# A change to a kernel

A Trainium2 kernel in raw Bass. Each change is traced through the code before it is run; then its result is given, and at the end why.

## The inputs

From the reference program:

~~~python
D_MODEL = 1024
BATCH = 1
SEQ = 256
DEPTH = 1
GRID_W = 64
CTX_LEN = 256
EPS = 1e-6
MLSTM_HEADS = 4
MLSTM_DH = 128
MLSTM_W = MLSTM_HEADS * MLSTM_DH
MLSTM_GATES = 2 * 2 * MLSTM_HEADS
MLSTM_CHUNK = 128
ATTN_Q_HEADS = 8
ATTN_KV_HEADS = 2
ATTN_GROUP = ATTN_Q_HEADS // ATTN_KV_HEADS
ATTN_DH = 64
ATTN_Q_W = ATTN_Q_HEADS * ATTN_DH
ATTN_KV_W = ATTN_KV_HEADS * ATTN_DH
WINDOW = 128
ATTN_BLOCK = 128
ROPE_BASE = 10000.0
ROPE_AXIS_FREQS = ATTN_DH // 4
N_BRANCH = 2
IN_SIZES = (MLSTM_W, MLSTM_W, MLSTM_W, MLSTM_W, MLSTM_GATES,
            ATTN_Q_W, ATTN_KV_W, ATTN_KV_W, N_BRANCH * D_MODEL)
D_IN = 4 * MLSTM_W + MLSTM_GATES + ATTN_Q_W + 2 * ATTN_KV_W + N_BRANCH * D_MODEL
PEER_HEADS = 8
PEER_N_KEYS = 128
PEER_N_EXPERTS = PEER_N_KEYS * PEER_N_KEYS
PEER_KEY_DIM = 256
PEER_HALF = PEER_KEY_DIM // 2
PEER_TOPK = 16
PEER_BLOCK = 128
D_MIX = D_MODEL
D_FOURIER = D_MIX // 4
FOURIER_GROUPS = 4
D_FG = D_FOURIER // FOURIER_GROUPS
HEAD_DIM = 64
CONV_WIDTH = 3
def setup_inputs(seed=0):
    out = dict(first_inputs(seed))
    for name, value in second_inputs(seed + 1).items():
        if name != "x":
            out[name + "_2"] = value
    return out
def setup_inputs(seed=0):
    import zlib
    import numpy as np
    out = dict(_drawn_inputs(seed))
    spreads = {}
    factors = {'mlstm_norm_g': 3.467,
     'attn_q_norm_g': 8.0,
     'attn_k_norm_g': 8.0,
     'attn_sink': 8.0,
     'norm1_2': 3.029,
     'norm2_2': 3.413,
     'rpb_2': 8.0,
     'b_rg_2': 64.0,
     'b_re_2': 8.0}
    for name, (base, spread) in spreads.items():
        noise = np.random.default_rng([zlib.crc32(name.encode()), seed]).standard_normal(out[name].shape)
        drawn = base * np.exp(spread * noise) if base else spread * noise
        out[name] = __import__('jax').numpy.asarray(drawn.astype(out[name].dtype))
    for name, factor in factors.items():
        out[name] = (out[name] * factor).astype(out[name].dtype)
    return out
~~~

## The kernel

This version passes the check below. Parts that the changes do not touch are left out, as marked.

~~~python
from contextlib import ExitStack
import numpy as np
import concourse.bass as bass
from concourse import mybir
F32 = mybir.dt.float32
F32R = mybir.dt.float32r
U32 = mybir.dt.uint32
ALU = mybir.AluOpType
ACT = mybir.ActivationFunctionType
X = mybir.AxisListType.X
P = 128
D = 1024
KD = D // P
T = 256
NT = T // P
# ... lines 16 to 19 left out
SLOTS = 4
HEADS = 4
# ... lines 22 to 25 left out
UNITS = NT * AH
RH = 8
TOPK = 16
NKEY = 128
PICKS = RH * TOPK
UNITS_P = NT * RH
SLOTS_P = NT * PICKS
ROWS_IN = 7
# ... lines 34 to 39 left out
QUADS = NE // QUAD
MAX_ROUNDS = T // ROOM
OUT_PARTS = 4
Q_SLABS = 12
# ... lines 44 to 58 stand in the diff
N_SLABS = S_MOE + QUADS * Q_SLABS
CONSTS = {}
_n = 0
for _name, _w in (("ident", P), ("ones", P), ("tri0", P), ("tri1", P), ("seen0", P), ("seen1", P),
                  ("window", NT * T), ("near", DH), ("cos", NT * 32), ("sin", NT * 32), ("iota", P),
                  ("dft_c", NT * T), ("dft_s", NT * T), ("dch_c", P), ("dch_s", P), ("pairs", 2)):
# ... lines 65 to 79 left out
    _n += _w
N_ROW = _n
# ... lines 82 to 90 stand in the diff
        def sb(name, n, dt=F32):
            return ctx.enter_context(nc.sbuf_tensor(name, [P, n], dt))
# ... lines 93 to 95 left out
        big = sb("big", 20080)
        scratch = sb("scratch", 4096)
        xT = sb("xT", KD * T)
        hT = sb("hT", KD * T)
        hcT = sb("hcT", KD * T)
# ... lines 101 to 110 left out
        ps = ctx.enter_context(nc.psum_tensor("ps", [P, 8 * 512], F32))
        def bank(b, n=512, at=0):
            return ps[:, b * 512 + at:b * 512 + at + n]
# ... lines 114 to 122 left out
        def at(t, o, n):
            return t[:, o:o + n]
# ... lines 125 to 136 left out
        gat = at(big, 7184, 64)
        aqN = at(big, 7248, 1024)
        akN = at(big, 8272, 512)
        avN = at(big, 8784, 512)
# ... lines 141 to 151 left out
        probsT = [at(big, 19052, 512), at(big, 19564, 512), at(hcT, 1536, 512)]
        decay = hcT
        logit = [at(hT, 0, 512), at(hT, 512, 512), at(hcT, 512, 512)]
        probs = [at(hT, 1024, 512), at(hT, 1536, 512), at(hcT, 1024, 512)]
        aN = at(big, 0, 1024)
        mT = at(big, 1024, 1024)
        aT = at(big, 2048, 1024)
# ... lines 159 to 167 stand in the diff
        dots = at(big, 16896, SLOTS_P)
        acts = at(big, 17152, SLOTS_P)
        wsel = at(big, 17408, SLOTS_P)
        diag = [at(big, 17664 + i * P, P) for i in range(DIAGS)]
        top1 = at(big, 18176, 2 * TOPK)
        idx1 = at(big, 18208, 2 * TOPK)
        idx1f = at(big, 18240, 2 * TOPK)
        top2 = at(big, 18272, TOPK)
        pos = at(big, 18288, TOPK)
        posab = at(big, 18304, 2 * TOPK)
# ... lines 178 to 185 stand in the diff
        fN = at(big, 5120, 512)
        hcv = at(big, 5632, 512)
# ... lines 188 to 197 left out
        xN = at(big, 0, NT * D)
# ... lines 199 to 211 left out
        i8 = at(big, M0 + 56, 8).bitcast(U32)
# ... lines 213 to 239 left out
        mod_filled = sem("mod_filled")
        mod_stored = sem("mod_stored")
# ... lines 242 to 247 left out
        bank_filled = sem("bank_filled")
        bank_emptied = sem("bank_emptied")
# ... lines 250 to 275 left out
        turn_stored = sem("turn_stored")
# ... lines 277 to 292 left out
        rscores_filled = sem("rscores_filled")
        rscores_stored = sem("rscores_stored")
# ... lines 295 to 298 left out
        rows_loaded = [sem(f"rows_loaded{i}") for i in range(ROWS_IN)]
# ... lines 300 to 330 left out
        dve_step = sem("dve_step")
        act_step = sem("act_step")
# ... lines 333 to 339 stand in the diff
            return (4, 5, 6, 1, 2, 7, 2)[i]
# ... lines 341 to 349 stand in the diff
            def load(n, slot, value):
                if value is not None:
# ... lines 352 to 355 left out
            for dst, src in ((xT, x_t), (hcT, ctx_t), (col, cols), (row, rows), (cst, consts)):
# ... lines 357 to 379 left out
        def _(pool):
            for s in range(SLOTS_P):
# ... lines 382 to 389 stand in the diff
                    out=uv[b], out_offset=None, in_=peer_uv,
                    in_offset=bass.IndirectOffsetOnAxis(ap=idxu[:, s:s + 1], axis=0)).then_inc(rows_loaded[b], 16)
        @block.scalar
        def _(act):
            steps = [0]
            def step(ins):
                steps[0] += 1
                ins.then_inc(act_step, 1)
# ... lines 398 to 400 left out
            def ada_row(n, buf, b=6):
                act.wait_ge(adarow_filled, n + 1)
                nc.scalar.activation(buf, bank(b), ACT.Copy).then_inc(adarow_stored, 1)
            for n in range(ADA_FIRST):
                ada_row(n, big[:, 0:512])
# ... lines 406 to 413 left out
            unit = [0]
            def empty(dst, func=ACT.Copy, scale=1.0, src=None):
                u = unit[0]
                unit[0] += 1
                act.wait_ge(bank_filled, u + 1)
                b = unit_bank(u)
                nc.scalar.activation(dst, bank(b) if src is None else src(b), func,
# ... lines 421 to 440 stand in the diff
            step(nc.scalar.activation(soft, soft, ACT.Exp, scale=-1.0))
            nc.scalar.activation(soft, soft, ACT.Ln, bias=1.0).then_inc(soft_ready, 1)
            for c in range(2):
                act.wait_ge(kT_filled, c + 1)
                nc.scalar.activation(
                    kTl.rearrange("p (h t) -> p h t", h=HEADS)[:, :, c * P:(c + 1) * P],
                    bank(6 + c).rearrange("p (h t) -> p h t", h=HEADS), ACT.Copy).then_inc(kT_stored, 1)
            for c in range(2):
                empty(aqN[:, c * 512:(c + 1) * 512])
            for c in range(2):
                empty(sigO[:, c * 512:(c + 1) * 512], ACT.Sigmoid)
            def merge_gates(c):
                empty(sigG[:, c * 512:(c + 1) * 512], ACT.Sigmoid)
# ... lines 454 to 460 left out
            for n in range(4):
# ... lines 462 to 466 left out
                nc.scalar.activation(pair[n % 2], bank(1 + n % 2), ACT.Copy).then_inc(smatT_stored, 1)
# ... lines 468 to 473 left out
            def turned(n, dst):
                act.wait_ge(turn_filled, n + 1)
                nc.scalar.activation(dst, bank(turn_bank(n)), ACT.Copy).then_inc(turn_stored, 1)
# ... lines 477 to 480 left out
            def attention(blk):
# ... lines 482 to 492 left out
                def store_turned(u):
# ... lines 494 to 496 left out
                    nc.scalar.activation(probsT[u % 3], bank(2 + u % 2), ACT.Copy).then_inc(probsT_stored, 1)
                first = blk * UNITS
                softmax(first)
                for u in range(first, first + UNITS):
                    if u + 1 < first + UNITS:
# ... lines 502 to 508 stand in the diff
            for n in range(2):
                turned(6 + n, aT[:, n * 512:(n + 1) * 512])
# ... lines 511 to 529 stand in the diff
                g = gsel[:, n * TOPK:(n + 1) * TOPK]
                nc.scalar.activation(g, g, ACT.Exp, accum_out=zsum[:, n:n + 1]).then_inc(texp_ready, 1)
            def weigh(s):
                c = slice(s, s + 1)
                act.wait_ge(dot_ready, s + 1)
                step(nc.scalar.activation(acts[:, c], dots[:, c], ACT.Gelu_apprx_tanh))
                step(nc.scalar.activation(wsel[:, c], acts[:, c], ACT.Copy, scale=gsel[:, c]))
                if s >= DIAGS:
                    act.wait_ge(slot_summed, s - DIAGS + 1)
                nc.scalar.activation(diag[s % DIAGS], ident, ACT.Copy, scale=wsel[:, c]).then_inc(diag_made, 1)
            expose(0)
            expose(1)
            for n in range(UNITS_P):
                if n + 2 < UNITS_P:
# ... lines 544 to 550 stand in the diff
            norm(3, hcT, lambda k: modc(1, 0, k, 1))
            norm(4, hT, lambda k: modc(1, 0, k, 0))
            for c in range(4):
                empty(kT2[:, c * 512:(c + 1) * 512])
            for c in range(4):
                empty(vN2[:, c * 512:(c + 1) * 512])
            for c in range(2):
                empty(qT2[:, c * 512:(c + 1) * 512])
            empty(fN)
            empty(hcv)
            for c in range(2):
                empty(gbc[:, c * 512:(c + 1) * 512])
            for n, dst in enumerate((tCS[:, 0:512], tCS[:, 512:1024], foT, catT[:, 0:512])):
                act.wait_ge(four_filled, n + 1)
                nc.scalar.activation(dst, bank(n % 2), ACT.Copy).then_inc(four_stored, 1)
# ... lines 566 to 568 left out
            norm(5, hT, lambda k: modc(1, 3, k, 0))
            for t in range(NT):
# ... lines 571 to 579 left out
            with act.Fori(0, n_rounds) as r:
                with act.Fori(0, QUADS) as q:
# ... lines 582 to 585 left out
                    nc.scalar.activation(xg[:, 512:1024], bank(0), ACT.Copy).then_inc(xg_high, 1)
# ... lines 587 to 589 left out
                    nc.scalar.activation(ye[:, 512:1024], bank(1), ACT.Copy).then_inc(ye_high, 1)
# ... lines 591 to 597 left out
        def _(pe):
            def weights(n, i=None):
                v = 16 * (n // SLOTS + 1)
                pe.wait_ge(slab_loaded[n % SLOTS], v if i is None else i * 16 + v)
                return slab[n % SLOTS]
# ... lines 603 to 605 left out
            def mm(*a, signal=None, **kw):
                ins = nc.tensor.matmul(*a, **kw)
                if signal is not None:
                    ins.then_inc(signal, 1)
                elif spent[0]:
                    ins.then_inc(slab_used, 1)
                    spent[0] = False
            def slab_done():
                assert not spent[0]
                spent[0] = True
            def chain(dst, pairs, signal=None):
                for k, (a, b) in enumerate(pairs):
                    last = k == len(pairs) - 1
                    mm(dst, a, b, start=k == 0, stop=last, signal=signal if last else None)
            pe.wait_ge(cond_ready, 1)
            cnd = conds.rearrange("p (k m c) -> p k m c", k=KD, m=2)
            def ada_rows(w, m, b=6):
                w = w.rearrange("p (k n) -> p k n", k=KD)
                for k in range(KD):
                    j = k % 4
                    mm(ps[32 * j:32 * j + 32, b * 512:(b + 1) * 512], cnd[:, k, m, :], w[:, k, :],
                       start=k < 4, stop=k >= 4, signal=adarow_filled if k == KD - 1 else None)
                slab_done()
            def ada_turn(n, buf, o=7 * 512):
                pe.wait_ge(adarow_stored, n + 1)
                if n:
                    pe.wait_ge(mod_stored, n)
                for j in range(4):
                    mm(ps[:, o + 2 * j:o + 2 * j + 2], buf[:, j * P:(j + 1) * P], const("pairs"), start=True, stop=True,
                       signal=mod_filled if j == 3 else None)
            def norm(i):
                b = norm_bank(i)
                sq = scratch[:, (i % 2) * 2048:(i % 2) * 2048 + 2048]
# ... lines 639 to 642 left out
            ada_rows(weights(ada_slab(0)), 0)
# ... lines 644 to 646 left out
            for n in range(ADA_FIRST):
                if n:
                    ada_rows(weights(ada_slab(n)), 0)
                ada_turn(n, big[:, 0:512])
            pe.wait_ge(mod_stored, ADA_FIRST)
            unit = [0]
# ... lines 653 to 659 stand in the diff
                    chain(bank(unit_bank(u), n, o), pairs, bank_filled if i == len(parts) - 1 else None)
            def by_token(h, t, w, n):
                return [(0, n, [(h[:, k * T + t * P:k * T + (t + 1) * P], w[:, k, 0:n]) for k in range(KD)])]
            def by_feature(h, w, j):
                return [(w[:, k, j * P:(j + 1) * P], h[:, k * T:(k + 1) * T]) for k in range(KD)]
# ... lines 665 to 681 stand in the diff
                for t in range(NT):
                    for o in range(0, 512, T):
                        spare.append((s, o, lambda w, t=t, o=o: [(hT[:, k * T + t * P:k * T + (t + 1) * P],
                                                                  w[:, k, o:o + T]) for k in range(KD)]))
            for s in range(S_MG, S_MG + 4):
                for j in range(4):
                    spare.append((s, (j % 2) * T, lambda w, j=j: by_feature(hT, w, j)))
            spare_at = [0]
            def fill_spare(count):
                for _ in range(count):
# ... lines 692 to 694 left out
                    u = unit[0]
                    if o == 0:
                        if u < UNITS_RING + 2:
                            pe.wait_ge(kT_stored, u - UNITS_RING + 1)
                        else:
                            pe.wait_ge(bank_emptied, u - 1)
                    else:
                        unit[0] += 1
                    chain(bank(unit_bank(u), T, o), pairs(k_view(s)), bank_filled if o else None)
                    if last_of_slab:
                        slab_done()
# ... lines 706 to 711 left out
            for c in range(2):
                for h in range(HEADS):
                    ins = nc.tensor.transpose(bank(6 + c, P, h * P), kN[:, (2 + c) * 512 + h * P:(2 + c) * 512 + (h + 1) * P],
                                              ident)
                ins.then_inc(kT_filled, 1)
# ... lines 717 to 723 left out
            for c in range(2):
                pe.wait_ge(kT_stored, c + 1)
                for h in range(HEADS):
                    o = h * T + c * P
                    ins = nc.tensor.matmul(bank(3 * c, P, h * P), qT[:, o:o + P], kTl[:, o:o + P],
                                           start=True, stop=True)
                ins.then_inc(qk_filled, 1)
            for n in range(6):
# ... lines 732 to 736 left out
                for h in range(HEADS):
                    ins = nc.tensor.matmul(ps[:, 4 * 512 + h * 256:4 * 512 + h * 256 + 129],
                                           pair[n % 2][:, h * P:(h + 1) * P], vA[:, c, h, :], start=True, stop=True)
                ins.then_inc(cloc_filled, 1)
                fill_spare(1)
            pe.wait_ge(bank_emptied, unit[0])
            for n in range(4):
# ... lines 744 to 746 left out
                for h in range(HEADS):
                    o = (2 * d + p) * 512 + h * P
                    ins = nc.tensor.transpose(bank(1 + n % 2, P, h * P), decay[:, o:o + P], ident)
                ins.then_inc(smatT_filled, 1)
# ... lines 751 to 759 left out
                for h in range(HEADS):
                    ins = nc.tensor.matmul(ps[:, 6 * 512 + h * 256:6 * 512 + h * 256 + 129],
                                           pair[n % 2][:, h * P:(h + 1) * P], vA[:, 2 + lc, h, :],
                                           start=True, stop=True)
                ins.then_inc(num_filled, 1)
            pe.wait_ge(num_used, 4)
            fill_spare(8)
            def turn(n, srcs):
                for j, s in enumerate(srcs):
                    ins = nc.tensor.transpose(bank(turn_bank(n), P, j * P), s, ident)
                ins.then_inc(turn_filled, 1)
# ... lines 771 to 776 left out
            def attention(blk):
# ... lines 778 to 787 left out
                def values(c, h):
                    if blk == 0:
                        o = (2, 3, 0, 1)[c] * P
                        return avN[:, o:o + P]
# ... lines 792 to 798 left out
                def turn_probs(u):
# ... lines 800 to 802 left out
                    for c in range(4):
                        ins = nc.tensor.transpose(bank(2 + u % 2, P, c * P), probs[u % 3][:, c * P:(c + 1) * P], ident)
                    ins.then_inc(probsT_filled, 1)
                def apply(u):
# ... lines 807 to 810 left out
                    chain(bank(4 + u % 2, P), [(probsT[u % 3][:, c * P:(c + 1) * P], values(c, h))
                                               for c in range(4)], head_filled)
                def ada_turned(n):
# ... lines 814 to 829 stand in the diff
                    if u > first:
                        apply(u - 1)
# ... lines 832 to 838 stand in the diff
                for n in range(2):
                    turn(4 + 2 * i + n, [src[:, t * 512 + j * P:t * 512 + (j + 1) * P]
                                         for j in (2 * n, 2 * n + 1) for t in range(NT)])
            pe.wait_ge(turn_stored, 8)
            for i, src in enumerate((mT, aT)):
                w = weights(S_BM + i).rearrange("p (k n) -> p k n", k=4)
                for b in range(4):
                    for j in range(2):
                        o = (2 * b + j) * P
                        chain(bank(4 * i + b, T, j * T), [(w[:, k, o:o + P], src[:, k * T:(k + 1) * T]) for k in range(4)],
                              branch_filled if (b, j) == (3, 1) else None)
                slab_done()
            def project_out(s0, src):
                for half in range(2):
                    w = weights(s0 + half).rearrange("p (k n) -> p k n", k=KD)
                    for b in range(2):
                        for j in range(2):
                            chain(bank(2 * half + b, T, j * T), by_feature(src, w, 2 * b + j),
                                  y_filled if b and j else None)
                    slab_done()
            pe.wait_ge(merged_ready, 4)
# ... lines 860 to 907 stand in the diff
            w = k_view(S_K2)
            for j in range(4):
                fill([(0, T, by_feature(hT, w, j)), (T, T, by_feature(hcT, w, j))])
            slab_done()
            w = k_view(S_V2)
            for h, t in ((hT, 0), (hT, 1), (hcT, 0), (hcT, 1)):
                fill(by_token(h, t, w, 512))
            slab_done()
            w = k_view(S_Q2)
            for j in range(0, 4, 2):
                fill([(0, T, by_feature(hT, w, j)), (T, T, by_feature(hT, w, j + 1))])
            slab_done()
            w = k_view(S_FH2)
            fill([(t * T, T, [(hT[:, k * T + t * P:k * T + (t + 1) * P], w[:, k, 0:T]) for k in range(KD)])
                  for t in range(NT)])
            fill([(0, T, by_feature(hT, w, 2)), (T, T, by_feature(hT, w, 3))])
            slab_done()
            w = k_view(S_G2)
            for j in range(0, 4, 2):
                fill([(0, T, by_feature(hT, w, j)), (T, T, by_feature(hT, w, j + 1))])
            slab_done()
            pe.wait_ge(bank_emptied, unit[0])
            pe.wait_ge(small2_loaded, 48)
            for n, name in enumerate(("dft_c", "dft_s")):
                tab = const(name)
                for j in range(2):
                    chain(bank(n, T, j * T), [(fN[:, t * T + j * P:t * T + (j + 1) * P], tab[:, t * T:(t + 1) * T])
                                              for t in range(NT)], four_filled if j else None)
            pe.wait_ge(four_stored, 2)
            for j in range(2):
                chain(bank(0, T, j * T), [(const("dch_c"), tCS[:, j * T:(j + 1) * T]),
# ... lines 939 to 949 left out
            pe.wait_ge(turn_stored, 14)
# ... lines 951 to 966 left out
            pe.wait_ge(turn_stored, 18)
# ... lines 968 to 971 left out
            with pe.Fori(0, n_rounds) as r:
                with pe.Fori(0, QUADS) as q:
                    t = r * QUADS + q
                    ring = r * (QUADS * Q_SLABS // SLOTS) + q * (Q_SLABS // SLOTS)
# ... lines 976 to 996 left out
                    for f in range(4):
                        ins = nc.tensor.transpose(bank(2, P, f * P), he[:, f * P:(f + 1) * P], ident)
                    ins.then_inc(heT_filled, 1)
# ... lines 1000 to 1021 left out
        def _(dve):
            V = nc.vector
            steps = [0]
            def step(ins):
                steps[0] += 1
                ins.then_inc(dve_step, 1)
# ... lines 1028 to 1036 left out
            def norm(i, src, dst, g, scale):
                b = norm_bank(i)
                dve.wait_ge(norm_sum, i + 1)
                step(V.tensor_scalar(rstd[:, :], bank(b, T), 1.0 / D, EPS, ALU.mult, ALU.add))
                V.reciprocal(rstd[:, :], rstd[:, :]).then_inc(norm_inv, 1)
                if scale is None:
                    step(V.tensor_copy(gain[:, :], g))
                else:
                    step(V.tensor_scalar(gain[:, :], scale, 1.0, None, ALU.add))
                    step(V.tensor_tensor(gain[:, :], gain[:, :], g, ALU.mult))
                dve.wait_ge(norm_rstd, i + 1)
                for k in range(KD):
                    V.scalar_tensor_tensor(out=dst[:, k * T:(k + 1) * T], in0=src[:, k * T:(k + 1) * T],
                                           scalar=gain[:, k:k + 1], in1=rstd[:, :], op0=ALU.mult,
                                           op1=ALU.mult).then_inc(norm_scaled if scale is not None else norm_done, 1)
            squares(0, xT)
            squares(1, hcT)
            md = mod.rearrange("p (n c) -> p n c", c=2)
            def ada(n, b=7, o=0):
                dve.wait_ge(mod_filled, n + 1)
                V.tensor_tensor(md[:, 4 * n:4 * (n + 1), :], bank(b, 8, o).rearrange("p (j c) -> p j c", c=2),
                                colv("b_ada")[:, 4 * n:4 * (n + 1)].unsqueeze(2).broadcast_to([P, 4, 2]),
                                ALU.add).then_inc(mod_stored, 1)
            for n in range(ADA_FIRST):
                ada(n)
            dve.wait_ge(mod_stored, ADA_FIRST)
            norm(0, xT, hT, colv("g_mix"), modp(0, 1, 0))
            dve.wait_ge(norm_scaled, KD)
            norm(1, hcT, hcT, colv("g_mix"), modp(0, 1, 1))
# ... lines 1066 to 1070 left out
            mst = L2[:, 272:296]
            exin, exout = L2[:, 296:400], L2[:, 400:504]
# ... lines 1073 to 1078 stand in the diff
                for d in range(2):
                    for p in range(4):
                        c = (p, p ^ 1)[d]
                        ins = V.tensor_tensor(v3(dst)[:, d, p, :], g4[:, c, d, gi, :], bg[:, d, gi, :], ALU.add)
            ins.then_inc(gates_biased, 1)
# ... lines 1084 to 1100 left out
            dve.wait_ge(bank_filled, 12)
            for n in range(8):
# ... lines 1103 to 1107 left out
                ins = V.tensor_reduce(rmax[:, 4 * n:4 * n + 4], rowb, X, ALU.max)
                if p >= 2:
                    dst = h3(decay[:, (2 * d + p - 2) * 512:(2 * d + p - 1) * 512])
                    ins = V.tensor_tensor(dst, rowb, const(f"seen{d}").unsqueeze(1).broadcast_to([P, HEADS, P]), ALU.add)
                ins.then_inc(rrow_used, 1)
            dve.wait_ge(rrow_used, 8)
            for n in range(4):
                ins = V.tensor_reduce(lmax[:, 4 * n:4 * n + 4], h3(decay[:, n * 512:(n + 1) * 512]), X, ALU.max)
# ... lines 1116 to 1204 left out
            dve.wait_ge(bank_emptied, 16)
# ... lines 1206 to 1214 left out
            dve.wait_ge(bank_emptied, 18)
# ... lines 1216 to 1237 left out
            def attention(blk, dst):
# ... lines 1239 to 1273 left out
                for u in range(first, first + UNITS):
                    if u >= first + 2:
                        finish(u - 2)
# ... lines 1277 to 1283 stand in the diff
            dve.wait_ge(branch_filled, 2)
            dve.wait_ge(bank_emptied, UNITS_B1)
# ... lines 1286 to 1301 left out
                        dve.wait_ge(x_updated, n * KD + j)
                        square(i, xT, j - 1)
# ... lines 1304 to 1311 stand in the diff
                step(V.match_replace(src, val[:, 0:8], src, BIG_NEG))
                step(V.max(val[:, 8:16], src))
                step(V.max_index(idx[:, 8:16], val[:, 8:16], src))
            q3 = lambda a: a.rearrange("p (q k) -> p q k", q=2)
# ... lines 1316 to 1332 stand in the diff
                step(V.tensor_copy(posab, posab.bitcast(U32)))
                step(V.tensor_tensor(tmpl, q3(posab).unsqueeze(3).broadcast_to(shape), i16, ALU.is_equal))
                step(V.tensor_tensor(tmpl, tmpl, q3(idx1f).unsqueeze(2).broadcast_to(shape), ALU.mult))
                step(V.tensor_reduce(found, peek.rearrange("p (n a) -> p n a", a=TOPK), X, ALU.add))
                step(V.scalar_tensor_tensor(out=idxf, in0=found[:, 0:TOPK], scalar=float(NKEY), in1=found[:, TOPK:2 * TOPK],
                                            op0=ALU.mult, op1=ALU.add))
                V.tensor_copy(idxu[:, n * TOPK:(n + 1) * TOPK], idxf).then_inc(idx_ready, 1)
                V.tensor_scalar(gsel[:, n * TOPK:(n + 1) * TOPK], top2, top2[:, 0:1], None,
                                ALU.subtract).then_inc(top_ready, 1)
                dve.wait_ge(top_ready, n + 1)
            def share(n):
                g = gsel[:, n * TOPK:(n + 1) * TOPK]
                dve.wait_ge(texp_ready, n + 1)
                step(V.reciprocal(zsum[:, n:n + 1], zsum[:, n:n + 1]))
                V.tensor_scalar(g, g, zsum[:, n:n + 1], None, ALU.mult).then_inc(gsel_ready, 1)
# ... lines 1348 to 1366 stand in the diff
            residual(1, 0, 5, 4, src=4)
            norm(3, hcT, hcT, colv("g1"), modp(1, 1, 1))
            dve.wait_ge(norm_scaled, 4 * KD)
            norm(4, xT, hT, colv("g1"), modp(1, 1, 0))
# ... lines 1371 to 1373 left out
            dve.wait_ge(bank_emptied, UNITS_B1 + UNITS_Q + UNITS_B2)
# ... lines 1375 to 1387 left out
            norm(5, xT, hT, colv("g2"), modp(1, 4))
            nr = NG + NE
            V.memset(lgp, BIG_NEG)
            for t in range(NT):
# ... lines 1392 to 1458 left out
def constants():
    f = np.float32
    c = np.zeros((P, N_CONST), f)
    def put(name, a):
        o, w = CONSTS[name]
        c[:, o:o + w] = np.asarray(a, f).reshape(P, w)
# ... lines 1465 to 1482 left out
    put("cos", np.cos(ang.astype(np.float64)))
    put("sin", np.sin(ang.astype(np.float64)))
    put("iota", np.broadcast_to(p[None, :], (P, P)))
    th = 2 * np.pi * (tok[:, :, None] * k[None, None, :] % T) / T
    put("dft_c", np.cos(th) / 16.0)
    put("dft_s", np.sin(th) / 16.0)
# ... lines 1489 to 1491 left out
    put("dch_c", np.where(same, np.cos(th), 0) / 8.0)
    put("pairs", (p[:, None] % 32) == np.arange(2)[None, :])
    put("dch_s", np.where(same, -np.sin(th), 0) / 8.0)
    return c
def kernel(**inputs):
# ... lines 1497 to 1502 left out
    def put(n, w):
        w = by_rows(w).reshape(P, -1)
        slabs[n, :, :w.shape[1]] = w
    for m, name in enumerate(("w_ada", "w_ada_2")):
        for s in range(ADA_SLABS):
            put(ada_slab(m * ADA_SLABS + s), a[name][0][:, s * 512:(s + 1) * 512])
    w = a["w_in"][0]
    put(S_Q, w[:, 0:512])
    put(S_K, w[:, 512:1024])
    put(S_V, w[:, 1024:1536])
    put(S_O, w[:, 1536:2048])
    put(S_GKV, np.concatenate([w[:, 2048:2064], w[:, 2576:2832]], axis=1))
# ... lines 1515 to 1521 stand in the diff
        put(S_OUT + s, a["w_out"][0][:, s * 512:(s + 1) * 512])
        put(S_OUT2 + s, a["w_out_2"][0][:, s * 512:(s + 1) * 512])
    w = a["w_in_2"][0]
    put(S_Q2, w[:, 256:768])
    put(S_K2, w[:, 768:1280])
    put(S_V2, w[:, 1280:1792])
    put(S_FH2, np.concatenate([w[:, 0:256], w[:, 2304:2560]], axis=1))
    put(S_G2, w[:, 1792:2304])
    for q in range(QUADS):
        es = slice(q * QUAD, (q + 1) * QUAD)
        s0 = S_MOE + q * Q_SLABS
        for b, name in enumerate(("w_gate_2", "w_up_2")):
            w = a[name][0, es].reshape(QUAD, 4, 2, P, 512).transpose(1, 3, 0, 2, 4)
            slabs[s0 + 4 * b:s0 + 4 * b + 4] = w.reshape(4, P, SLAB)
        w = a["w_down_2"][0, es].reshape(QUAD, 4, P, D).transpose(1, 2, 0, 3)
# ... lines 1537 to 1542 left out
    for i, n in enumerate(("c", "c_ctx", "c_2", "c_ctx_2")):
# ... lines 1544 to 1552 left out
    subk = a["peer_sub_keys"][0].transpose(3, 0, 1, 2).reshape(P, -1)
# ... lines 1554 to 1571 left out
~~~

## The check

Each version is built for the chip and then run in the instruction-level simulator with its race detector on. The run must end, and the outputs must be finite and agree with the reference within bounds. A version can fail by a data race, a semaphore race, a deadlock, NaN or inf, wrong values, a read of memory that it has not written, or a refusal by the build. The simulator fills memory that was never written with NaN and refuses most reads of bytes that still belong to an earlier tile.

## Change 1, to the kernel above

~~~diff
--- before.py
+++ after.py
@@ -44,15 +44,16 @@
 ADA_SLABS = 6 * D // 512
 ADA_FIRST = 4
 S_ADA = 0
-S_K, S_V, S_GKV, S_Q, S_AQ, S_O, S_MG = (ADA_FIRST + i for i in range(7))
-ADA_MIX = 12
-ADA_LATE = ADA_FIRST + ADA_MIX
+S_K, S_V, S_GKV, S_Q = (ADA_FIRST + 3 * i for i in range(4))
+ADA_EARLY = 8
+ADA_MIXED = ADA_FIRST + ADA_EARLY
+S_AQ, S_O, S_MG = S_Q + 3, S_Q + 4, S_Q + 5
 S_ADA2 = S_MG + 4
-S_BM = S_ADA2 + ADA_MIX
+S_BM = S_ADA2 + 2 * ADA_SLABS - ADA_MIXED
 S_BA = S_BM + 1
 S_OUT = S_BA + 1
 S_QUERY = S_OUT + 2
-S_K2 = S_QUERY + 12
+S_K2 = S_QUERY + 4
 S_V2, S_Q2, S_FH2, S_G2 = (S_K2 + i for i in range(1, 5))
 S_OUT2 = S_G2 + 1
 S_MOE = S_OUT2 + 2
@@ -82,9 +83,11 @@
 def ada_slab(n):
     if n < ADA_FIRST:
         return S_ADA + n
-    if n < ADA_LATE:
-        return S_ADA2 + n - ADA_FIRST
-    return S_QUERY + 3 * ((n - ADA_LATE) // 2) + 1 + (n - ADA_LATE) % 2
+    if n < ADA_MIXED:
+        return S_K + 3 * ((n - ADA_FIRST) // 2) + 1 + (n - ADA_FIRST) % 2
+    return S_ADA2 + n - ADA_MIXED
+QUERY_AT = (5, 10, 15, 20, 44, 49, 54, 59, 108, 113, 118, 123)
+SCORES_AT = (24, 64, 128)
 def two_block_kernel(nc, w_stream, cond, x_t, ctx_t, ctx2_t, consts, cols, rows, sub_keys, rpb,
                      peer_uv, w_four, w_router, out):
     with ExitStack() as ctx:
@@ -159,9 +162,9 @@
         merged = at(big, 3072, 2048)
         tmpm = [at(big, 5120, 512), at(big, 5632, 512)]
         sigG = scratch
-        qTr = at(big, 0, 4096)
-        subk = at(big, 4096, 2048)
-        sc = [at(scratch, 0, 2048), at(scratch, 2048, 2048)]
+        qTr = at(big, 18688, 1024)
+        subk = at(scratch, 2048, 2048)
+        sc = [at(scratch, 0, 1024), at(scratch, 1024, 1024)]
         xtok = at(big, 14336, NT * D).rearrange("p (t d) -> p t d", t=NT)
         idxu = at(big, 16384, SLOTS_P).bitcast(U32)
         gsel = at(big, 16640, SLOTS_P)
@@ -178,8 +181,8 @@
         found = at(big, 18336, 2 * TOPK)
         idxf = at(big, 18368, TOPK)
         zsum = at(big, 18384, UNITS_P)
-        uv = [at(big, (3 + i) % ROWS_IN * 2 * D, 2 * D) for i in range(ROWS_IN)]
-        ada_buf = [at(hcT, i * 512, 512) for i in range(2)]
+        uv = [at(big, i * 2 * D, 2 * D) for i in range(ROWS_IN)]
+        ada_buf = [at(scratch, i * 512, 512) for i in range(2)]
         kT2 = at(big, 0, 2048)
         vN2 = at(big, 2048, 2048)
         qT2 = at(big, 4096, 1024)
@@ -333,7 +336,8 @@
         pool_step = sem("pool_step")
         block = ctx.enter_context(nc.Block())
         UNITS_B1 = 4 + 4 + 4 + 2 + 2 + 2 + 8
-        RING_Q = 5
+        RING_E = 5
+        RING_Q = 2
         UNITS_RING = 4 + 4 + 4 + 2
         UNITS_Q = 8
         def norm_bank(i):
@@ -341,9 +345,11 @@
         def unit_bank(u):
             if UNITS_RING <= u < UNITS_B1:
                 return 6 + u % 2
-            return (u - UNITS_B1) % RING_Q if UNITS_B1 <= u < UNITS_B1 + UNITS_Q else u % 8
+            if u < UNITS_B1 + UNITS_Q:
+                return u % (RING_E if u < UNITS_RING else RING_Q)
+            return u % 8
         def turn_bank(n):
-            return n if n < 8 else n - 8 if n < 12 else n - 12
+            return n if n < 8 else n % 2 if n < 12 else n - 12
         UNITS_B2 = 14
         @block.sync
         def _(sp):
@@ -382,8 +388,6 @@
                 b = s % ROWS_IN
                 if s % TOPK == 0:
                     pool.wait_ge(idx_ready, s // TOPK + 1)
-                if s == 4:
-                    pool.wait_ge(rscores_stored, 4 * NT)
                 if s >= ROWS_IN:
                     pool.wait_ge(slot_summed, s - ROWS_IN + 1)
                 nc.gpsimd.indirect_dma_start(
@@ -421,20 +425,27 @@
                                      scale=scale).then_inc(bank_emptied, 1)
             norm(0, hT, lambda k: modc(0, 0, k, 0))
             norm(1, hcT, lambda k: modc(0, 0, k, 1))
+            def early_rows(i):
+                for j in range(2):
+                    ada_row(ADA_FIRST + 2 * i + j, ada_buf[j], 6 + j)
             for c in (2, 3, 0, 1):
                 empty(kN[:, c * 512:(c + 1) * 512], scale=KEY_SCALE)
+            early_rows(0)
             for c in (2, 3, 0, 1):
                 empty(vA[:, c, :, 0:P], src=lambda b: bank(b).rearrange("p (h v) -> p h v", h=HEADS))
+            early_rows(1)
             for c in (2, 3, 0, 1):
                 u = unit[0]
                 unit[0] += 1
                 act.wait_ge(bank_filled, u + 1)
-                nc.scalar.activation(gat[:, c * 16:(c + 1) * 16], bank(u % 8, 16), ACT.Copy)
-                nc.scalar.activation(akN[:, c * P:(c + 1) * P], bank(u % 8, P, 16), ACT.Copy)
-                nc.scalar.activation(avN[:, c * P:(c + 1) * P], bank(u % 8, P, 16 + P),
+                nc.scalar.activation(gat[:, c * 16:(c + 1) * 16], bank(unit_bank(u), 16), ACT.Copy)
+                nc.scalar.activation(akN[:, c * P:(c + 1) * P], bank(unit_bank(u), P, 16), ACT.Copy)
+                nc.scalar.activation(avN[:, c * P:(c + 1) * P], bank(unit_bank(u), P, 16 + P),
                                      ACT.Copy).then_inc(bank_emptied, 1)
+            early_rows(2)
             for c in range(2):
                 empty(qT[:, c * 512:(c + 1) * 512])
+            early_rows(3)
             soft = small[:, 64:96]
             act.wait_ge(gates_biased, 1)
             step(nc.scalar.activation(soft, small[:, 32:64], ACT.Abs))
@@ -502,7 +513,7 @@
                         softmax(u + 1)
                     store_turned(u)
                     if blk == 0 and u % 4 != 3:
-                        ada_row(ADA_FIRST + u // 4 * 3 + u % 4, hcT[:, 0:512])
+                        ada_row(ADA_MIXED + u // 4 * 3 + u % 4, hcT[:, 0:512])
             attention(0)
             for n in range(2):
                 turned(4 + n, mT[:, n * 512:(n + 1) * 512])
@@ -511,19 +522,18 @@
             act.wait_ge(y_filled, 2)
             act.dma_start(subk, sub_keys).then_inc(subk_loaded, 16)
             norm(2, hT, lambda k: modc(0, 3, k, 0))
-            for s in range(4):
-                for c in range(2):
-                    empty(qTr[:, (2 * s + c) * 512:(2 * s + c + 1) * 512])
-                for j in range(2):
-                    ada_row(ADA_LATE + 2 * s + j, ada_buf[j], 6 + j)
-            for t in range(NT):
-                for b in range(4):
-                    act.wait_ge(rscores_filled, t * 4 + b + 1)
-                    nc.scalar.activation(sc[t][:, b * 512:(b + 1) * 512], bank(4 * t + b),
+            def queries_out(c):
+                empty(qTr[:, c * 512:(c + 1) * 512])
+            def scores_out(s):
+                for t in range(NT):
+                    act.wait_ge(rscores_filled, 2 * s + t + 1)
+                    nc.scalar.activation(sc[t][:, s % 2 * 512:(s % 2 + 1) * 512], bank(2 + t),
                                          ACT.Copy).then_inc(rscores_stored, 1)
+            queries_out(0)
+            queries_out(1)
+            scores_out(0)
             for n in range(4):
                 turned(8 + n, xtok[:, n // 2, (n % 2) * 512:(n % 2 + 1) * 512])
-            act.wait_ge(mod_filled, 2 * ADA_SLABS)
             act.dma_start(hcT[:, :], ctx2_t).then_inc(ctx2_loaded, 16)
             def expose(n):
                 act.wait_ge(top_ready, n + 1)
@@ -544,7 +554,12 @@
                     expose(n + 2)
                 act.wait_ge(gsel_ready, n + 1)
                 for k in range(TOPK):
-                    weigh(n * TOPK + k)
+                    s = n * TOPK + k
+                    weigh(s)
+                    if s - 1 in QUERY_AT[1::2]:
+                        queries_out(QUERY_AT.index(s - 1) // 2 % 2)
+                    if s - 1 in SCORES_AT:
+                        scores_out(1 + SCORES_AT.index(s - 1))
             act.wait_ge(slot_summed, SLOTS_P)
             for dst, src in ((bias2, rpb), (wf, w_four), (wr, w_router)):
                 act.dma_start(dst, src).then_inc(small2_loaded, 16)
@@ -653,7 +668,7 @@
             def fill(parts, after=None):
                 u = unit[0]
                 unit[0] += 1
-                ring = RING_Q if UNITS_B1 <= u < UNITS_B1 + UNITS_Q else 8
+                ring = RING_E if u < UNITS_RING else 8
                 if u >= ring:
                     pe.wait_ge(bank_emptied, u - ring + 1)
                 for i, (o, n, pairs) in enumerate(parts):
@@ -665,17 +680,32 @@
             def k_view(n, width=512):
                 return weights(n)[:, 0:KD * width].rearrange("p (k n) -> p k n", k=KD)
             tiles = ((hT, 0), (hT, 1), (hcT, 0), (hcT, 1))
-            for s, width in ((S_K, 512), (S_V, 512), (S_GKV, 272)):
+            def early_turns(i):
+                for j in range(2):
+                    ada_turn(ADA_FIRST + 2 * i + j, ada_buf[j], 5 * 512 + 8 * j)
+            def early_rows(i):
+                for j in range(2):
+                    n = ADA_FIRST + 2 * i + j
+                    ada_rows(weights(ada_slab(n)), 0, 6 + j)
+            for i, (s, width) in enumerate(((S_K, 512), (S_V, 512), (S_GKV, 272))):
                 w = k_view(s, width)
                 for n, (h, t) in enumerate(tiles):
                     if s == S_K and n % 2 == 0:
                         pe.wait_ge(norm_done, (n // 2 + 1) * KD)
                     fill(by_token(h, t, w, width))
+                    if i and n == 1:
+                        early_turns(i - 1)
                 slab_done()
+                early_rows(i)
             w = k_view(S_Q)
             for j in range(0, 4, 2):
                 fill([(0, T, by_feature(hT, w, j)), (T, T, by_feature(hT, w, j + 1))])
+                if j == 0:
+                    early_turns(2)
             slab_done()
+            early_rows(3)
+            early_turns(3)
+            pe.wait_ge(mod_stored, ADA_MIXED)
             pe.wait_ge(bank_emptied, unit[0])
             spare = []
             for s in (S_AQ, S_O):
@@ -814,16 +844,16 @@
                     if n >= mixed[0]:
                         ada_turn(n, hcT[:, 0:512])
                         mixed[0] = n + 1
-                mixed = [ADA_FIRST]
+                mixed = [ADA_MIXED]
                 scores(first)
                 scores(first + 1)
                 for u in range(first, first + UNITS):
                     if blk == 0:
-                        n = ADA_FIRST + u // 4 * 3 + u % 4
+                        n = ADA_MIXED + u // 4 * 3 + u % 4
                         if u:
                             ada_turned(n - 1)
                         if u % 4 != 3:
-                            ada_rows(weights(ada_slab(n)), n // ADA_SLABS)
+                            ada_rows(weights(ada_slab(n)), 1)
                     turn_probs(u)
                     if u + 2 < first + UNITS:
                         scores(u + 2)
@@ -832,7 +862,7 @@
                 apply(first + UNITS - 1)
             pe.wait_ge(turn_stored, 4)
             attention(0)
-            pe.wait_ge(mod_stored, ADA_LATE)
+            pe.wait_ge(mod_stored, 2 * ADA_SLABS)
             pe.wait_ge(m_ready, 1)
             pe.wait_ge(head_stored, UNITS)
             for i, src in enumerate((hN, aN)):
@@ -860,48 +890,51 @@
             project_out(S_OUT, merged)
             norm(2)
             pe.wait_ge(norm_done, 3 * KD)
-            def late_turn(n):
-                ada_turn(n, ada_buf[n % 2], 5 * 512 + 8 * (n % 2))
-            for s in range(4):
-                w = k_view(S_QUERY + 3 * s)
-                late = ADA_LATE + 2 * s
-                for j in range(0, 4, 2):
-                    fill([(0, T, by_feature(hT, w, j)), (T, T, by_feature(hT, w, j + 1))])
-                    if s and j == 0:
-                        late_turn(late - 2)
-                        late_turn(late - 1)
-                slab_done()
-                for j in range(2):
-                    ada_rows(weights(ada_slab(late + j)), 1, 6 + j)
-            late_turn(2 * ADA_SLABS - 2)
-            late_turn(2 * ADA_SLABS - 1)
-            pe.wait_ge(mod_stored, 2 * ADA_SLABS)
-            pe.wait_ge(bank_emptied, unit[0])
+            def query(c):
+                u = UNITS_B1 + c // 2
+                if c % 2 == 0 and c >= 4:
+                    pe.wait_ge(bank_emptied, u - RING_Q + 1)
+                w = k_view(S_QUERY + c // 4)
+                chain(bank(unit_bank(u), T, (c % 2) * T), by_feature(hT, w, c % 4), bank_filled if c % 2 else None)
+                if c % 4 == 3:
+                    slab_done()
+            def key_scores(s):
+                pe.wait_ge(bank_emptied, UNITS_B1 + 2 * s + 2)
+                if s:
+                    pe.wait_ge(rscores_stored, 2 * s)
+                for t in range(NT):
+                    for j in range(4):
+                        ins = nc.tensor.matmul(bank(2 + t, P, j * P), qTr[:, j * T + t * P:j * T + (t + 1) * P],
+                                               subk[:, (4 * s + j) * P:(4 * s + j + 1) * P], start=True, stop=True)
+                    ins.then_inc(rscores_filled, 1)
+            for c in range(4):
+                query(c)
+            unit[0] += UNITS_Q
             pe.wait_ge(subk_loaded, 16)
-            for t in range(NT):
-                for b in range(4):
-                    for j in range(4):
-                        hp = 4 * b + j
-                        ins = nc.tensor.matmul(bank(4 * t + b, P, j * P), qTr[:, hp * T + t * P:hp * T + (t + 1) * P],
-                                               subk[:, hp * P:(hp + 1) * P], start=True, stop=True)
-                    ins.then_inc(rscores_filled, 1)
-            pe.wait_ge(rscores_stored, 8)
+            key_scores(0)
+            for n in range(4):
+                if n >= 2:
+                    pe.wait_ge(turn_stored, 8 + n - 1)
+                turn(8 + n, [hT[:, (4 * (n % 2) + k) * T + (n // 2) * P:(4 * (n % 2) + k) * T + (n // 2 + 1) * P]
+                             for k in range(4)])
+            pe.wait_ge(turn_stored, 12)
             zeros512 = cst[:, CONSTS["window"][0]:CONSTS["window"][0] + 512]
             pe.wait_ge(zeros_ready, 1)
             def open_sums():
                 for b in range(4):
                     mm(bank(4 + b), ones, zeros512, start=True, stop=True)
-            for n in range(4):
-                turn(8 + n, [hT[:, (4 * (n % 2) + k) * T + (n // 2) * P:(4 * (n % 2) + k) * T + (n // 2 + 1) * P]
-                             for k in range(4)])
             open_sums()
             for s in range(SLOTS_P):
-                t = s // PICKS
+                t = s // TOPK % NT
                 pe.wait_ge(diag_made, s + 1)
                 for c in range(KD):
                     o = (4 + c // 2) * 512 + (c % 2) * T + t * P
                     mm(ps[:, o:o + P], uv[s % ROWS_IN][:, D + c * P:D + (c + 1) * P], diag[s % DIAGS], start=False,
                        stop=True, skip_group_check=True, signal=slot_summed if c == KD - 1 else None)
+                if s in QUERY_AT:
+                    query(4 + QUERY_AT.index(s))
+                if s in SCORES_AT:
+                    key_scores(1 + SCORES_AT.index(s))
             norm(3)
             norm(4)
             pe.wait_ge(norm_done, 5 * KD)
@@ -1073,6 +1106,8 @@
             v3 = lambda t: t.rearrange("p (d c h) -> p d c h", d=2, c=4)
             g4 = gat.rearrange("p (c d g h) -> p c d g h", c=4, d=2, g=2)
             bg = rowv("b_gates").rearrange("p (d g h) -> p d g h", d=2, g=2)
+            for n in range(ADA_FIRST, ADA_MIXED):
+                ada(n, 5, 8 * (n % 2))
             dve.wait_ge(bank_emptied, 12)
             dve.wait_ge(norm_done, 2 * KD)
             for gi, dst in ((0, li), (1, fg)):
@@ -1277,7 +1312,7 @@
                     if u + 2 < first + UNITS:
                         logits(u + 2)
                     if blk == 0 and u and (u - 1) % 4 != 3:
-                        ada(ADA_FIRST + (u - 1) // 4 * 3 + (u - 1) % 4)
+                        ada(ADA_MIXED + (u - 1) // 4 * 3 + (u - 1) % 4)
                 finish(first + UNITS - 2)
                 finish(first + UNITS - 1)
             attention(0, aN)
@@ -1304,8 +1339,6 @@
             residual(0, 0, 2, 2)
             norm(2, xT, hT, colv("g_ffn"), modp(0, 4))
             V.memset(cst[:, CONSTS["window"][0]:CONSTS["window"][0] + 512], 0.0).then_inc(zeros_ready, 1)
-            for n in range(ADA_LATE, 2 * ADA_SLABS):
-                ada(n, 5, 8 * (n % 2))
             def top16(src, val, idx):
                 step(V.max(val[:, 0:8], src))
                 step(V.max_index(idx[:, 0:8], val[:, 0:8], src))
@@ -1316,17 +1349,21 @@
             shape = [P, 2, TOPK, TOPK]
             tmpl = peek.rearrange("p (q k a) -> p q k a", q=2, k=TOPK)
             i16 = iota[:, 0:TOPK].unsqueeze(1).unsqueeze(1).broadcast_to(shape)
-            def choose(n):
-                t, h = n // RH, n % RH
-                for q in range(2):
-                    hp = 2 * h + q
-                    top16(sc[t][:, hp * P:(hp + 1) * P], top1[:, q * TOPK:(q + 1) * TOPK],
-                          idx1.bitcast(U32)[:, q * TOPK:(q + 1) * TOPK])
-                cand = sc[t][:, h * 256:(h + 1) * 256]
+            def cand_of(n):
+                o = n // NT // 2 % 2 * 512 + n // NT % 2 * 256
+                return sc[n % NT][:, o:o + 256]
+            def search_half(n, q):
+                if q == 0:
+                    dve.wait_ge(rscores_stored, n // NT // 2 * 2 + n % NT + 1)
+                top16(cand_of(n)[:, q * P:(q + 1) * P], top1[:, q * TOPK:(q + 1) * TOPK],
+                      idx1.bitcast(U32)[:, q * TOPK:(q + 1) * TOPK])
+            def search_sums(n):
+                cand = cand_of(n)
                 step(V.tensor_tensor(cand.rearrange("p (a b) -> p a b", a=TOPK),
                                      top1[:, 0:TOPK].unsqueeze(2).broadcast_to([P, TOPK, TOPK]),
                                      top1[:, TOPK:2 * TOPK].unsqueeze(1).broadcast_to([P, TOPK, TOPK]), ALU.add))
                 top16(cand, top2, pos.bitcast(U32))
+            def look_up(n):
                 step(V.tensor_copy(idx1f, idx1.bitcast(U32)))
                 step(V.tensor_scalar(posab.bitcast(U32)[:, 0:TOPK], pos.bitcast(U32), 4, None, ALU.logical_shift_right))
                 step(V.tensor_scalar(posab.bitcast(U32)[:, TOPK:2 * TOPK], pos.bitcast(U32), 15, None, ALU.bitwise_and))
@@ -1348,19 +1385,25 @@
             def dot(s):
                 dve.wait_ge(rows_loaded[s % ROWS_IN], 16 * (s // ROWS_IN + 1))
                 u = uv[s % ROWS_IN][:, 0:D]
-                V.tensor_tensor_reduce(out=u, in0=u, in1=xtok[:, s // PICKS, :], scale=1.0, scalar=0.0, op0=ALU.mult,
+                V.tensor_tensor_reduce(out=u, in0=u, in1=xtok[:, s // TOPK % NT, :], scale=1.0, scalar=0.0, op0=ALU.mult,
                                        op1=ALU.add, accum_out=dots[:, s:s + 1]).then_inc(dot_ready, 1)
-            dve.wait_ge(rscores_stored, 4)
-            choose(0)
-            choose(1)
-            dve.wait_ge(rscores_stored, 8)
+            for n in range(2):
+                search_half(n, 0)
+                search_half(n, 1)
+                search_sums(n)
+                look_up(n)
             dve.wait_ge(turn_stored, 12)
             for n in range(UNITS_P):
-                if n + 2 < UNITS_P:
-                    choose(n + 2)
                 share(n)
                 for k in range(TOPK):
                     dot(n * TOPK + k)
+                    if n + 2 < UNITS_P:
+                        if k == 1 or k == 5:
+                            search_half(n + 2, k // 4)
+                        if k == 9:
+                            search_sums(n + 2)
+                        if k == 13:
+                            look_up(n + 2)
             dve.wait_ge(ctx2_loaded, 16)
             squares(3, hcT)
             dve.wait_ge(slot_summed, SLOTS_P)
@@ -1515,7 +1558,7 @@
     put(S_AQ, w[:, 2064:2576])
     for s in range(4):
         put(S_MG + s, w[:, 2832 + s * 512:2832 + (s + 1) * 512])
-        put(S_QUERY + 3 * s, a["peer_w_query"][0][:, s * 512:(s + 1) * 512])
+        put(S_QUERY + s, a["peer_w_query"][0][:, s * 512:(s + 1) * 512])
     put(S_BM, a["w_branch_m"][0])
     put(S_BA, a["w_branch_a"][0])
     for s in range(2):
~~~

### Trace

1. Hunks in the diff's order.
   - Slab numbers: K/V/GKV/Q spaced by 3, `ADA_MIXED` = 12, `S_QUERY` with 4 slabs.
   - `ada_slab`, `QUERY_AT`, `SCORES_AT`: new index maps.
   - Buffers: `qTr` at big 18688 (1024 wide), `subk` in scratch 2048, `sc` in scratch 0 and 1024.
   - `uv` in plain order from big 0, `ada_buf` in scratch 0 and 512.
   - Banks: early units u%5, query units u%2, turns 8..11 n%2.
   - Pool: the `rscores_stored` wait at s == 4 goes.
   - ACT: `early_rows`, `queries_out`, `scores_out`; the query work moves into the slot loop, and the `mod_filled` wait goes.
   - PE: early rows and turns, mixed ada from 12, `query` and `key_scores` inside the slot loop, slots by head then token tile.
   - DVE: early `ada`; `choose` split into `search_half`, `search_sums` and `look_up`, placed among the dots.
   - Host: query slabs at `S_QUERY + s`.

2. Slab order. S_K=4, S_V=7, S_GKV=10, S_Q=13, and `ada_slab(4..11)` = 5,6,8,9,11,12,14,15. S_AQ=16, S_O=17, S_MG=18, S_ADA2=22, S_BM=34, S_QUERY=38, S_K2=42. PE reads K, ada 4 and 5, V, ada 6 and 7, and so on, which is stream order. S_MOE is 49 before and after. Closed.

3. Early banks. Units 0..13 use banks 0..4, with `pe.wait_ge(bank_emptied, u - ring + 1)`; unit 5 waits for 1, unit 13 for 9. Rows use banks 6 and 7, turns bank 5. Does norm 1, on bank 5 by `(4, 5, 6, 1, 2, 7, 2)[i]`, meet a turn? The first turn follows unit 5, after `norm_done` 2*KD. Turn 5 waits `mod_stored` 5, so DVE has left bank 5. ACT stores rows 4 and 5 after units 0..3, and PE needs them after unit 5, which needs only `bank_emptied` 1. DVE's `ada(4)` precedes its `bank_emptied` 12 wait. No cycle in the printed lines; 1066 to 1070 are left out.

4. `ada_buf` in scratch. norm 0 reads scratch 0..2047 on PE before the fills. ACT writes `ada_buf` only after `adarow_filled` 5, signalled later on PE. The Trainium skill's tensor-engine page says that MATMULs start and complete in program order, so those reads are over. Rows 6 and 7 signal after turns 4 and 5 have read the buffers. `pe.wait_ge(mod_stored, ADA_MIXED)` precedes the gate fills that lead to `sigG`. Closed.

5. Query data. `query(c)` fills unit 28 + c//2, banks 0,1. `key_scores(s)` waits `bank_emptied` 28+2s+2 and writes banks 2,3. Turns 8..11 take banks 0,1 after that wait for s=0, and `turn_stored` 12 is met before slot 0. `qTr` half 0 is rewritten at ACT's slot 11, after `bank_filled` for unit 30, which PE signals after `key_scores(0)`. Set 2 of scores overwrites set 0 after weigh(65); `search_sums(3)` comes at n=1,k=9, before dot 26. Head is n//2 and token tile n%2 in `cand_of`, `dot` and the PE slot, so the meaning agrees. `qTr` ends at 19712 of 20080; where `peek` lies is left out.

6. Row buffers without the s == 4 wait. `uv` covers big 0..14335, and `qTr` and `subk` are no longer there. Gather 0 follows `idx_ready` 1, which follows the first key scores and so the output projection's reads of `merged`. Closed.

7. Slot loop: is any wait now behind its own producer? ACT's loop begins with unchanged lines:
   - `if n + 2 < UNITS_P:` / `expose(n + 2)`
   - `act.wait_ge(gsel_ready, n + 1)`
   - then the `weigh` calls.
   `expose(n)` begins `act.wait_ge(top_ready, n + 1)`. At n=0 ACT therefore waits for `top_ready` 3 before weigh(0).

   The `top_ready` increment stands at the end of `look_up`. The DVE prologue runs `look_up` for 0 and 1, so `top_ready` is 2. `look_up(2)` is called in the n=0 loop at `if k == 13:`, after dot(13). The old code ran `choose(n + 2)` before `share(n)` and the dots.

8. Can DVE reach dot(13) while ACT stands in `expose(2)`? `share(0)` needs `texp_ready` 1, which `expose(0)` gave. dot(0) to dot(6) use the seven first gathers, and `search_half(2, 0)` and `(2, 1)` need `rscores_stored` 1, already met. dot(7) executes `dve.wait_ge(rows_loaded[s % ROWS_IN], 16 * (s // ROWS_IN + 1))`, that is `rows_loaded[0]` >= 32. Only gather 7 brings it from 16 to 32.

   Pool at s=7: `pool.wait_ge(slot_summed, s - ROWS_IN + 1)`, that is >= 1. `slot_summed` 1 comes from PE's slot 0, behind `pe.wait_ge(diag_made, s + 1)` with s=0. `diag_made` 1 comes from ACT's weigh(0), behind `expose(2)`.

   The ring is closed: ACT waits for `top_ready` 3 from DVE; DVE waits at dot(7) for gather 7; Pool waits for slot 0's sum; PE waits for ACT's first diagonal.

9. Could another instruction break the ring? `top_ready` is incremented only in `look_up` among the printed lines, `diag_made` only in `weigh`, and each engine here follows its written block. DVE would need 14 dots against 7 row buffers and no freed slot. Timing does not alter those counts.

10. The remaining places. PE's `query(4)` at slot 5 waits for `bank_emptied` 29, already given. `slab_done` at c=7 is followed by an unsignalled slot matmul, so `slab_used` still increments. The later queries and scores would be in order if the loop advanced: `search_half(4, 0)` after dot(33) needs `scores_out(1)` after weigh(25).

11. Weighing. The early modulation, bank rings and score layout close on the printed lines; omitted aliases cannot be settled. The cycle in steps 7 and 8 is met on every schedule at the first slot, before any output. The forecast is a deadlock: ACT in `expose(2)`, DVE at dot(7), Pool at gather 7 and PE at slot 0.

Verdict before the run: it deadlocks (chance of passing: 3 in 100).

### Result

The version deadlocked.

~~~text
DeadlockException: Deadlock detected!
simulate(): machine quiescent with 54 timeline(s) still parked — deadlock:
  core 0 I-11094: parked on SemWait { wait: SyncWait { sync_type: semaphore, id: 104, ant_name: Some("slab_used"), wait_mode: sem_ge_reg, wait_value: None, wait_reg: Some("SP_tmp_67") }, receive_overhead_ns: 0 }
  core 0 I-1610: parked on SemWait { wait: SyncWait { sync_type: semaphore, id: 167, ant_name: Some("top_ready"), wait_mode: sem_ge_imm, wait_value: Some(3), wait_reg: None }, receive_overhead_ns: 8 }
  core 0 I-259: parked on SemWait { wait: SyncWait { sync_type: semaphore, id: 180, ant_name: Some("slot_summed"), wait_mode: sem_ge_imm, wait_value: Some(1), wait_reg: None }, receive_overhead_ns: 8 }
  core 0 I-5117: parked on SemWait { wait: SyncWait { sync_type: semaphore, id: 179, ant_name: Some("diag_made"), wait_mode: sem_ge_imm, wait_value: Some(1), wait_reg: None }, receive_overhead_ns: 29 }
[cut]
~~~

## Trying a fix

Steps 7 and 8 found it: I-1610 is ACT's `expose(2)` at `top_ready` 3, I-259 Pool's gather 7 at `slot_summed` 1, I-5117 PE's slot 0 at `diag_made` 1. DVE's dot(7) lies in the cut. ACT must weigh unit n before exposing n + 2.

~~~diff
--- before.py
+++ after.py
@@ -551,6 +551,4 @@
             expose(1)
             for n in range(UNITS_P):
-                if n + 2 < UNITS_P:
-                    expose(n + 2)
                 act.wait_ge(gsel_ready, n + 1)
                 for k in range(TOPK):
@@ -561,4 +559,6 @@
                     if s - 1 in SCORES_AT:
                         scores_out(1 + SCORES_AT.index(s - 1))
+                if n + 2 < UNITS_P:
+                    expose(n + 2)
             act.wait_ge(slot_summed, SLOTS_P)
             for dst, src in ((bias2, rpb), (wf, w_four), (wr, w_router)):
~~~

ACT now weighs all 16 slots of unit n first, so rows free up and DVE reaches `look_up(n + 2)` after dot 16n+13. `expose(n + 2)` still precedes `share(n + 2)` by a whole unit. The queries and scores inside the loop find their counts met. The remaining risk lies in what the deadlock hid: the place of `peek` beside `qTr`, and races in the slot loop. A pass is likely. Chance of passing: 86 in 100.

The patched version passed the check.

The pass confirms that moving `expose(n + 2)` behind unit n's weighs cures the deadlock; the version was not run on a chip. "ACT must weigh unit n before exposing n + 2" is too strong: gather 16n+13 waits for `slot_summed` 16n+7, so the seven weighs 16n to 16n+6 suffice. The patch gives up the exponential ahead of unit n's weighs. Calling `look_up(n + 2)` by k=6, with both `search_half` calls and `search_sums(n + 2)` ahead of it, would be another place, untried.

## Why change 1 failed

The deciding rule comes from the code: on its engine, a wait may not stand before the work that its producer needs, here through the row buffers. Before the change `choose(n + 2)` ran ahead of `share(n)` and the dots, so the same ACT lines got their count without any slot of that unit being freed. The counts do not depend on timing, so a chip would hang too (not run).

The trace in hindsight. Steps 7 and 8 decided it and hold.

Steps 5 and 10 miscount the units. `UNITS_B1 = 4 + 4 + 4 + 2 + 2 + 2 + 8` is 26, not 28, so `query(c)` fills unit 26 + c//2, `key_scores(s)` waits for `bank_emptied` 28 + 2s, `qTr` half 0 is rewritten after `bank_filled` for unit 28, and `query(4)` waits for `bank_emptied` 27. The parity of the units, and so the banks, and the order of the waits stay as traced, so neither conclusion changes.

The patched version moves one call and leaves the rest alone. Its pass shows that the doubts of steps 3 and 5 about left-out lines and the place of `peek` fail nothing in the check. The trace named no second fault, and none showed.

To carry over. When a change moves the producer of a semaphore into a loop that recycles buffers, find each consumer's wait and count how many buffers must be freed before the new increment. If that number is above zero and the freeing work stands behind that wait on the consumer's engine, the loop stops at that wait.
